# A change to a kernel

A Trainium2 kernel in raw Bass. Each change is traced through the code before it is run; then its result is given, and at the end why.

## The inputs

From the reference program:

~~~python
D_MODEL = 1024
BATCH = 1
SEQ = 256
DEPTH = 1
MLA_HEADS = 8
MLA_Q_RANK = 384
MLA_KV_RANK = 256
MLA_NOPE = 64
MLA_ROPE = 32
MLA_V = 64
MLA_SCALE = 1.0 / math.sqrt(MLA_NOPE + MLA_ROPE)
ROPE_THETA = 10000.0
FOX_HEADS = 8
FOX_DIM = 64
FOX_SCALE = 1.0 / math.sqrt(FOX_DIM)
D_FF = 2816
CONV_WIDTH = 3
BLOCK_Q = 128
EPS = 1e-6
N_ADA = 6
IN_SPLITS = (
    MLA_Q_RANK,
    MLA_KV_RANK,
    MLA_ROPE,
    FOX_HEADS * FOX_DIM,
    FOX_HEADS * FOX_DIM,
    FOX_HEADS * FOX_DIM,
    FOX_HEADS,
    D_MODEL,
    D_MODEL,
)
D_IN = sum(IN_SPLITS)
IN_OFFSETS = tuple(int(v) for v in np.cumsum(IN_SPLITS)[:-1])
D_MIX = D_MODEL
D_CONV = D_MIX // 2
D_ATTN = D_MIX - D_CONV
CONV_GROUPS = 8
HEAD_DIM = 64
V_DIM = 2 * HEAD_DIM
N_HEADS = D_ATTN // V_DIM
Q_WIDTH = N_HEADS * 2 * HEAD_DIM
D_IN_2 = 3 * D_CONV + 2 * Q_WIDTH + N_HEADS * V_DIM
Q_BLOCK = 128
N_EXPERT_GROUPS = 4
EXPERTS_PER_GROUP = 8
TOP_K = 2
D_EXPERT = D_MODEL // 2
_drawn_inputs = setup_inputs
def setup_inputs(seed=0):
    out = dict(first_inputs(seed))
    for name, value in second_inputs(seed + 1).items():
        if name != "x":
            out[name + "_2"] = value
    return out
def setup_inputs(seed=0):
    import zlib
    import numpy as np
    out = dict(_drawn_inputs(seed))
    spreads = {}
    factors = {'q_norm_g': 3.365,
     'kv_norm_g': 2.671,
     'conv_b': 3.641,
     'q_norm_g_2': 2.728,
     'k_norm_g_2': 3.502,
     'lambda_k2_2': 3.998,
     'conv_out_g_2': 11.115,
     'attn_subln_g_2': 12.358,
     'ffn_norm_g_2': 5.17}
    for name, (base, spread) in spreads.items():
        noise = np.random.default_rng([zlib.crc32(name.encode()), seed]).standard_normal(out[name].shape)
        drawn = base * np.exp(spread * noise) if base else spread * noise
        out[name] = __import__('jax').numpy.asarray(drawn.astype(out[name].dtype))
    for name, factor in factors.items():
        out[name] = (out[name] * factor).astype(out[name].dtype)
    return out
~~~

## The kernel

This version passes the check below. Parts that the changes do not touch are left out, as marked.

~~~python
import math
from contextlib import ExitStack
import numpy as np
import concourse.bass as bass
from concourse import mybir
F32 = mybir.dt.float32
F32R = mybir.dt.float32r
I32 = mybir.dt.int32
ALU = mybir.AluOpType
ACT = mybir.ActivationFunctionType
AX_X = mybir.AxisListType.X
P = 128
SEQ = 256
TT = SEQ // P
# ... lines 15 to 41 left out
FIRST_BANKS = (3, 1, 6, 7)
# ... lines 43 to 47 left out
Y_PASS = 4 * PAIRS + 2
# ... lines 49 to 153 left out
def two_pi_parts():
    parts, rest = [], 2 * math.pi
    for _ in range(3):
# ... lines 157 to 161 left out
def build(nc, t, out):
    ctx = ExitStack()
    sems = {}
    def S(name):
        if name not in sems:
            sems[name] = ctx.enter_context(nc.semaphore(name))
        return sems[name]
    def sb(name, shape, dt=F32):
        return ctx.enter_context(nc.sbuf_tensor(name, shape, dt))
    with ctx:
        ps = ctx.enter_context(nc.psum_tensor("ps", [P, 8, 512], F32))
# ... lines 173 to 212 left out
        ident = sb("ident", [P, P])
        tri_ones = sb("tri_ones", [P, 2 * P])
        tri, ones = tri_ones[:, 0:P], tri_ones[:, P:2 * P]
# ... lines 216 to 296 left out
        lsel, oh1, oh2, etmp, l2 = (rt(TT, EPG) for _ in range(5))
        m1, m2, wm, w1, w2 = (rt(TT) for _ in range(5))
# ... lines 299 to 316 left out
        hnH = aH[:, 0:8, :].rearrange("p a b -> p (a b)").rearrange("p (t d) -> p t d", t=TT)
        hnL = aL[:, 0:8, :].rearrange("p a b -> p (a b)").rearrange("p (t d) -> p t d", t=TT)
# ... lines 319 to 326 left out
        items, n_chunk, base_loaded, _ = dense_items()
# ... lines 328 to 362 left out
        def _(sp):
# ... lines 364 to 414 left out
            for i in range(6):
                tt, cs = i % 2, (slice(0, 512), slice(512, 768), slice(768, 1024))[i // 2]
                sp.wait_ge(S("y_sum"), n * Y_PASS + max(i - 1, 0))
# ... lines 418 to 420 left out
        def _(pool):
# ... lines 422 to 429 left out
            link(nc.gpsimd.memset(ident[:], 0.0))
            link(nc.gpsimd.affine_select(out=ident[:], in_=ident[:], compare_op=ALU.not_equal, fill=1.0, base=0,
# ... lines 432 to 475 left out
        def _(act):
# ... lines 477 to 788 left out
            for i in range(4):
# ... lines 790 to 792 left out
                nc.scalar.activation(hnH[:, tt, cs], ps[:, 4 + 2 * tt + hf, :], ACT.Copy).then_inc(S("hn_high"), 1)
                nc.scalar.activation(y_tok[tt][:, cs], ps[:, 4 + 2 * tt + hf, :], ACT.Copy).then_inc(S("y_sum"), 1)
            act.wait_ge(S("y_sum"), 4)
# ... lines 796 to 799 left out
            def gather_out(turn, i, bank):
                act.wait_ge(S("gathered"), turn * 4 + (i + 1))
                for kk in range(2):
                    g2 = ROW["ffn_g2"] + 2 * i + kk
                    ins = nc.scalar.activation(xg[:, 2 * i + kk, :], ps[:, bank, SEQ * kk:SEQ * kk + SEQ], ACT.Copy,
# ... lines 805 to 815 left out
            with act.Fori(0, n) as p:
                for i in range(4):
                    gather_out(p * TURNS, i, FIRST_BANKS[i])
# ... lines 819 to 861 left out
        def _(pe):
            def mm(o_, l, r, start, stop):
                return nc.tensor.matmul(o_, l, r, start=start, stop=stop, skip_group_check=True)
            def chunk(name, ci, xh, xl, by_token, banks=None, first=True, last=True, ready=None, between=None):
# ... lines 866 to 871 left out
                for kk in range(kn):
                    k = k0 + kk
                    if kk and between is not None:
# ... lines 875 to 877 left out
                    st, sp_ = first and k == 0, last and k == it["kn"] - 1
                    h = wh[:, c % CHUNKS, kk * n:(kk + 1) * n]
                    l = wl[:, c % CHUNKS, kk * n:(kk + 1) * n]
                    if by_token:
                        for tt in range(TT):
                            ts = slice(tt * P, tt * P + P)
                            o_ = ps[:, b0 + tt, 0:n]
                            mm(o_, xh[:, k, ts], h, st, False)
                            mm(o_, xl[:, k, ts], h, False, False)
                            ins = mm(o_, xh[:, k, ts], l, False, sp_)
                    else:
                        for m in range(n // P):
                            cs = slice(m * P, m * P + P)
                            o_ = ps[:, b0 + m // 2, 256 * (m % 2):256 * (m % 2) + 256]
                            mm(o_, h[:, cs], xh[:, k, :], st and m % 2 == 0, False)
                            mm(o_, h[:, cs], xl[:, k, :], False, False)
                            ins = mm(o_, l[:, cs], xh[:, k, :], False, sp_)
                ins.then_inc(S("chunk_used"), 1)
            def linear(name, xh, xl, by_token, banks=None, first=True, last=True, ready=None):
                for ci in range(len(IT[name]["chunks"])):
                    chunk(name, ci, xh, xl, by_token, banks, first, last, ready)
            def ada_part(third, i):
# ... lines 900 to 902 left out
                for kk in range(2):
                    k = 2 * i + kk
                    for q in range(4):
                        ins = mm(ps[32 * q:32 * q + 1, 7, :], cact[:, k:k + 1], w[:, kk, 512 * q:512 * q + 512],
                                 k == 0, k == KD - 1)
                ins.then_inc(S("ada_used"), 1)
            def ada_cols(name, c0):
# ... lines 910 to 912 left out
                for kk in range(it["kn"]):
                    k = it["srcs"][0][1] + kk
                    n = it["n"] // 4
                    for q in range(4):
                        ins = mm(ps[32 * q:32 * q + 1, 7, c0:c0 + n], cact[:, k:k + 1], w[:, kk, n * q:n * q + n],
                                 k == 0, k == KD - 1)
                ins.then_inc(S("ada_used"), 1)
            def turn_cols(i, c0, n):
                pe.wait_ge(S("ada_row"), i)
                for c in range(c0, c0 + n, P):
                    ins = nc.tensor.transpose(ps[:, 6, c:c + P], ada_row[:, c:c + P], ident[:])
                ins.then_inc(S("ada_turned"), 1)
            def ada_turn(n):
                pe.wait_ge(S("ada_row"), n)
                for s in range(4):
                    ins = nc.tensor.transpose(ps[:, 6, s * P:s * P + P], ada_row[:, s * P:s * P + P], ident[:])
                ins.then_inc(S("ada_turned"), 1)
            def norm_totals(n, bank, k0=0, k1=KD):
                rows_n = 2 if n == 2 else 1
                for k in range(k0, k1):
                    pe.wait_ge(S("norm_sq"), SQ_BASE[n] + k + 1)
                    for tt in range(TT):
                        ins = mm(ps[:, bank, rows_n * tt:rows_n * tt + rows_n], n_sq[:, k, tt * P:tt * P + P],
                                 gain_sq[:, k, :] if n == 2 else ones[:, 0:1], k == 0 and tt == 0, k == KD - 1)
                if k1 == KD:
                    ins.then_inc(S("norm_sum"), 1)
            def norm_spread(ready, count, src, bank, c0=0):
                pe.wait_ge(S(ready), count)
                for tt in range(TT):
                    ins = mm(ps[:, bank, c0 + tt * P:c0 + tt * P + P], src[:, tt:tt + 1].to_broadcast([P, P]), ident[:],
# ... lines 943 to 946 left out
            for k in range(KD):
                ins = mm(ps[:, 2 + k // 4, P * (k % 4):P * (k % 4) + P], cact[:, k:k + 1].to_broadcast([P, P]), ident[:],
# ... lines 949 to 955 left out
            def keep_warm(n):
                for _ in range(n):
                    mm(ps[:, IT["cq"]["acc"], 0:P], ones, ident[:], True, True)
# ... lines 959 to 979 left out
            for j in range(5):
                for tt in range(TT):
                    src = cqkv[:, tt, j * P:j * P + P]
                    ins = nc.tensor.transpose(ps[:, 4 + j // 2, 256 * (j % 2) + P * tt:256 * (j % 2) + P * tt + P], src, ident[:])
# ... lines 984 to 991 left out
            mm(ps[:, 6, 264:272], ones, logf[:, 0, :], False, False)
# ... lines 993 to 1009 left out
            for i in range(4):
                for src, bank, sem, free in ((q_tok, 4, "q_turned", "qT_out"), (k_tok, 6, "k_turned", "kT_out")):
                    if i >= 2:
                        pe.wait_ge(S(free), i - 1)
                    for hh in range(2):
                        for tt in range(TT):
                            c0 = 256 * hh + P * tt
                            ins = nc.tensor.transpose(ps[0:QK, bank + i % 2, c0:c0 + P], src[:, tt, 2 * i + hh, :], ident[:])
                    ins.then_inc(S(sem), 1)
            def fox_scores(a):
                if a >= 2:
                    pe.wait_ge(S("att_in"), a)
                for tt, (c0, n) in enumerate(((0, P), (P, 2 * P))):
# ... lines 1023 to 1025 left out
                    for i in range(2):
                        r = slice(64 * i, 64 * i + HEADS)
                        ins = mm(ps[:, 2 + i, c0:c0 + n], ident[r, 64 * i + a + i:64 * i + a + i + 1].to_broadcast([HEADS, P]),
# ... lines 1029 to 1040 left out
            def turn(a):
# ... lines 1042 to 1044 left out
                for i, c0 in enumerate((0, P, 2 * P)):
                    ins = nc.tensor.transpose(ps[:, 4, i * P:i * P + P], prob_of(a)[:, c0:c0 + P], ident[:])
# ... lines 1047 to 1098 left out
            for m in range(4):
                o_ = ps[:, it["acc"] + m // 2, 256 * (m % 2):256 * (m % 2) + 256]
                for kk in range(2):
                    h = wh[:, c % CHUNKS, kk * it["n"] + m * P:kk * it["n"] + m * P + P]
                    l = wl[:, c % CHUNKS, kk * it["n"] + m * P:kk * it["n"] + m * P + P]
                    mm(o_, h, hH[:, 6 + kk, :], False, False)
                    mm(o_, h, hL[:, 6 + kk, :], False, False)
                    ins = mm(o_, l, hH[:, 6 + kk, :], False, kk == 1)
# ... lines 1107 to 1129 left out
            for m in range(KD):
                o_ = ps[:, 4 + m // 2, 256 * (m % 2):256 * (m % 2) + 256]
                for kk in range(2):
                    h = wh[:, (it["c0"] + kk) % CHUNKS, m * P:m * P + P]
                    l = wl[:, (it["c0"] + kk) % CHUNKS, m * P:m * P + P]
                    mm(o_, h, aH[:, 8 + kk, :], False, False)
                    mm(o_, h, aL[:, 8 + kk, :], False, False)
                    ins = mm(o_, l, aH[:, 8 + kk, :], False, kk == 1)
# ... lines 1138 to 1157 left out
            def turn_in(src, bank, sem):
                for i in range(2):
                    for hh in range(2):
                        for tt in range(TT):
                            h = 2 * i + hh
                            ins = nc.tensor.transpose(ps[:, bank + i, 256 * hh + P * tt:256 * hh + P * tt + P],
                                                      src[:, tt, h * P:h * P + P], ident[:])
# ... lines 1165 to 1168 left out
            mm(ps[:, 0, 0:2], ones, lam[:, 0:2], True, True).then_inc(S("lam_steps"), 1)
# ... lines 1170 to 1186 left out
            def turn2(h):
# ... lines 1188 to 1190 left out
                for i, c0 in enumerate((0, P, 2 * P)):
                    ins = nc.tensor.transpose(ps[:, 4, i * P:i * P + P], prob_of(N1 + 2 * h)[:, c0:c0 + P], ident[:])
                ins.then_inc(S("diff_turned"), 1)
            def turn_o2(h):
# ... lines 1195 to 1197 left out
                for tt in range(TT):
                    ins = nc.tensor.transpose(ps[:, 5 - h % 2, P * tt:P * tt + P], o2[:, tt, h * P:h * P + P], ident[:])
# ... lines 1200 to 1223 left out
            pe.wait_ge(S("cg_out"), 2)
            chunk("bg", 0, hH, hL, False)
            values2(1)
            scores2(3)
            chunk("bg", 1, hH, hL, False)
            turn2(2)
            turn_o2(0)
            chunk("bg", 2, hH, hL, False)
            values2(2)
            turn2(3)
            chunk("bg", 3, hH, hL, False)
            values2(3)
            turn_o2(1)
            pe.wait_ge(S("att_in"), N1 + N2)
            it = IT["w2o_attn"]
            c = it["c0"]
            pe.wait_ge(S("chunk_low"), c + 1)
            pe.wait_ge(S("mix_low"), 1)
            for m in (4, 5, 6, 7, 0, 1, 2, 3):
                if m == 0:
                    pe.wait_ge(S("cy_ready"), 2)
                cs = slice(m * P, m * P + P)
                o_ = ps[:, m // 2, 256 * (m % 2):256 * (m % 2) + 256]
                mm(o_, wh[:, c % CHUNKS, cs], aH[:, 4, :], m % 2 == 0, False)
                mm(o_, wh[:, c % CHUNKS, cs], aL[:, 4, :], False, False)
                ins = mm(o_, wl[:, c % CHUNKS, cs], aH[:, 4, :], False, False)
            ins.then_inc(S("chunk_used"), 1)
            o_in = ("mix_low", [1, 2, 3, 4])
            turn_o2(2)
            chunk("w2o_attn", 1, aH[:, 4:8], aL[:, 4:8], False, 0, True, False, o_in)
            pe.wait_ge(S("cv_sq"), 1)
            pe.wait_ge(S("o2_out"), 3)
            for tt in range(TT):
                for m in range(4):
                    c0 = 8 * tt + 2 * m
                    ins = mm(ps[:, 6, c0:c0 + 2], csq[:, m, tt * P:tt * P + P], half_ind[:], tt == 0 and m == 0, True)
            ins.then_inc(S("cv_sum"), 1)
            turn_o2(3)
            chunk("w2o_attn", 2, aH[:, 4:8], aL[:, 4:8], False, 0, True, False, o_in)
            pe.wait_ge(S("cv_rstd"), 1)
            for m in range(4):
                for tt in range(TT):
                    for g in range(2):
                        c0 = 8 * tt + 2 * m + g
                        ins = mm(ps[64 * g:64 * g + 64, 6 + m // 2, 256 * (m % 2) + P * tt:256 * (m % 2) + P * tt + P],
                                 rstd[:, c0:c0 + 1].to_broadcast([P, 64]), ident[:], tt == 0 and m % 2 == 0, True)
            ins.then_inc(S("cv_bc"), 1)
            chunk("w2o_attn", 3, aH[:, 4:8], aL[:, 4:8], False, 0, True, False, o_in)
            for ci in range(3):
                chunk("w2o_conv", ci, aH, aL, False, 0, False, True, ("mix_low", [5, 6, 7, 8]))
            def router(k):
                pe.wait_ge(S("xT_ready"), XT_BASE[4] + max(k + 1, 2))
                for tt in range(TT):
                    ins = mm(lg[:, tt, :], xT[:, k, tt * P:tt * P + P], wr[:, k, :], k == 0 and tt == 0, k == KD - 1)
                return ins
            def turn_res(i):
                hf, tt = divmod(i, 2)
                for j in range(4):
                    ins = nc.tensor.transpose(ps[:, 4 + 2 * tt + hf, j * P:j * P + P],
                                              xT[:, 4 * hf + j, tt * P:tt * P + P], ident[:])
                ins.then_inc(S("res_turned"), 1)
            pe.wait_ge(S("router_scaled"), 1)
            pe.wait_ge(S("mixF"), 4)
            it = IT["w2o_conv"]
            c = it["c0"] + 3
            pe.wait_ge(S("chunk_low"), c + 1)
            pe.wait_ge(S("mix_low"), 8)
            for m in range(KD):
                cs = slice(m * P, m * P + P)
                o_ = ps[:, m // 2, 256 * (m % 2):256 * (m % 2) + 256]
                mm(o_, wh[:, c % CHUNKS, cs], aH[:, 3, :], False, False)
                mm(o_, wh[:, c % CHUNKS, cs], aL[:, 3, :], False, False)
                ins = mm(o_, wl[:, c % CHUNKS, cs], aH[:, 3, :], False, True)
                if m % 2:
                    ins.then_inc(S("chunk_used" if m == KD - 1 else "w2o_bank"), 1)
                if m in (3, 5):
                    router(m - 3)
                    router(m - 2)
            for k in range(4, KD):
                ins = router(k)
# ... lines 1304 to 1309 stand in the diff
            mm(ps[:, 2, 32:64], ones_r, s0, False, False)
# ... lines 1311 to 1325 stand in the diff
                    mm(ps[:, 5, 256:259], pick[:, tt, P * r:P * r + P], comb[:, tt, pair, :], tt == 0, tt == TT - 1)
                for tt in range(TT):
                    ins = nc.tensor.transpose(ps[:, 5, P * tt:P * tt + P], pick[:, tt, P * r:P * r + P], ident[:])
                ins.then_inc(S("pick_turned"), 1)
            def gate_or_up(p, part, q):
                for half in range(2):
                    u = GATE_AT[q] + 2 * part + half
                    pe.wait_ge(*unit_loaded(u, p))
                    w = unit(u)
                    for kk in range(4):
                        k = 4 * half + kk
                        if part == 0 and q % 2 == 0 and k % 2 == 0:
                            pe.wait_ge(S("xg_out"), p * (4 * TURNS) + (2 * q + k // 2 + 1))
                        for j in range(2):
                            c0 = 64 * (2 * (q % 2) + j)
                            ins = mm(ps[64 * j:64 * j + 64, part, :], xg[:, k, c0:c0 + 64],
                                     w[:, 2048 * j + 512 * kk:2048 * j + 512 * kk + 512], k == 0, k == KD - 1)
                    ins.then_inc(S("unit_used"), 1)
            def down(p, q, hf, bank):
                pe.wait_ge(*unit_loaded(DOWN_AT[q] + hf, p))
                w = unit(DOWN_AT[q] + hf)
                for k in range(4):
                    for j in range(2):
                        ins = mm(ps[64 * j:64 * j + 64, bank, :], eactT[:, k, 64 * j:64 * j + 64],
                                 w[:, 2048 * j + 512 * k:2048 * j + 512 * k + 512], k == 0, k == 3)
                ins.then_inc(S("unit_used"), 1)
            def put(q, tt, c0, n, bank):
                r = slice(P * tt, P * tt + P)
                mm(ps[:, bank, 0:n], pickT[:, q % 2, r], eH[:, c0:c0 + n], True, False)
                mm(ps[:, bank, 0:n], pickT[:, q % 2, r], eL[:, c0:c0 + n], False, True).then_inc(S("e_put"), 1)
            def puts(p, q):
                pe.wait_ge(S("pickT_out"), p * PAIRS + (q + 1))
                if q:
                    pe.wait_ge(S("y_sum"), p * Y_PASS + (4 * q + 4))
                for hf in range(2):
                    pe.wait_ge(S("e_low"), p * E_PASS + (2 * q + hf + 1))
                    for tt in range(TT):
                        put(q, tt, 512 * hf, 512, (3, 6, 4, 7)[2 * hf + tt])
            def turn_act(p, q):
                pe.wait_ge(S("e_act"), p * PAIRS + (q + 1))
                for f in range(4):
                    ins = nc.tensor.transpose(ps[:, 2, f * P:f * P + P], eact[:, f * P:f * P + P], ident[:])
                ins.then_inc(S("e_turned"), 1)
            pe.wait_ge(S("npass_ready"), 1)
# ... lines 1370 to 1379 stand in the diff
                    y_sum = p * Y_PASS + (4 * q - 4)
                    gathers = q % 2 and q < PAIRS - 1
                    def next_slots():
                        pe.wait_ge(S("pickT_out"), pair + 1)
                        slots_of(parity if q % 2 else (q // 2) % 2, 1 - q % 2, q + 1)
                    if q == 1:
                        pe.wait_ge(S("e_silu"), pair)
                    gate_or_up(p, 0, q)
                    if q == 0:
                        pe.wait_ge(S("sel"), 2)
                        slots_of(0, 0, 0)
                    elif q == 1:
                        turn_act(p, 0)
                        pe.wait_ge(S("pickT_out"), pair)
                        slots_of(0, 1, 1)
                    else:
                        puts(p, q - 2)
                    gate_or_up(p, 1, q)
                    if gathers:
                        pe.wait_ge(S("pick_half"), turn * 2 + 2)
                        for i in range(2):
                            if q > 1:
                                pe.wait_ge(S("y_sum"), y_sum + (2 * i + 2))
                            gather(parity, i, 6 + i)
                    if q:
                        pe.wait_ge(S("e_actT"), pair)
                        for hf in range(2):
                            if q > 1:
                                pe.wait_ge(S("y_sum"), y_sum + (2 * hf + 1))
                            down(p, q - 1, hf, 3 + hf)
                            if hf == 0 and q < PAIRS - 1:
                                next_slots()
                            if gathers:
                                pe.wait_ge(S("xg_out"), turn * 4 + (hf + 1))
                                gather(parity, 2 + hf, 6 + hf)
                        turn_act(p, q)
                puts(p, PAIRS - 2)
                pe.wait_ge(S("e_actT"), p * PAIRS + PAIRS)
                down(p, PAIRS - 1, 0, 0)
                for quarter in range(2):
                    if quarter == 0:
                        pe.wait_ge(*unit_loaded(PER_PASS - 1, p))
                    else:
                        pe.wait_ge(S("quarter_loaded"), p * 16 + 16)
                    w = unit(PER_PASS - 1)[:, 2048 * quarter:2048 * quarter + 2048]
                    for k in range(4):
                        for j in range(2):
                            ins = mm(ps[64 * j:64 * j + 64, 1 + quarter, 0:256], eactT[:, k, 64 * j:64 * j + 64],
                                     w[:, 1024 * j + 256 * k:1024 * j + 256 * k + 256], k == 0, k == 3)
                    ins.then_inc(S("unit_used" if quarter else "quarter_done"), 1)
                    if quarter == 0:
                        pe.wait_ge(S("e_low"), p * E_PASS + (2 * PAIRS - 1))
                        pe.wait_ge(S("pickT_out"), p * PAIRS + PAIRS)
                        pe.wait_ge(S("y_sum"), p * Y_PASS + (4 * PAIRS))
                        for tt in range(TT):
                            put(PAIRS - 1, tt, 0, 512, 3 + tt)
                for quarter in range(2):
                    pe.wait_ge(S("e_low"), p * E_PASS + (2 * PAIRS + quarter))
                    for tt in range(TT):
                        put(PAIRS - 1, tt, 512 + 256 * quarter, 256, (6, 7, 0, 5)[2 * quarter + tt])
                pe.wait_ge(S("y_sum"), p * Y_PASS + (Y_PASS + 4))
        @block.vector
        def _(dve):
            chain = [0]
            V = nc.vector
            def link(ins):
                chain[0] += 1
                ins.then_inc(S("dve_chain"), 1)
                dve.wait_ge(S("dve_chain"), chain[0])
            def split(name, a=0, b=None):
                it = IT[name]
                for ci in range(a, len(it["chunks"]) if b is None else b):
                    c = it["c0"] + ci
                    dve.wait_ge(S("chunk_high"), c + 1)
                    src, n = raw_chunk(it, ci)
                    V.tensor_tensor(wl[:, c % CHUNKS, 0:n], src, wh[:, c % CHUNKS, 0:n].bitcast(F32), ALU.subtract)\
                        .then_inc(S("chunk_low"), 1)
            def done(name):
                dve.wait_ge(S("chunk_used"), IT[name]["c1"])
            def mean_sq(dst, src, width, sem):
                V.tensor_scalar(dst, src, 1.0 / width, EPS, ALU.mult, ALU.add).then_inc(S(sem), 1)
            def norm_mean(n, count, bank):
                rows_n = 2 if n == 2 else 1
                dve.wait_ge(S("norm_sum"), count)
                cols = ps[:, bank, 0:rows_n * TT].rearrange("p (t r) -> p r t", t=TT)
# ... lines 1465 to 1929 left out
                                ps[:, IT["cg"]["acc"] + i, :].rearrange("p (a b) -> p a b", a=2),
                                cz[:, 2 * i:2 * i + 2, :], ALU.mult).then_inc(S("cg_out"), 1)
            logits_in(N1 + 4)
            logits_in(N1 + 5)
            mean_o2(0)
            split("bg", 2, 3)
            scale_o2(0)
            diffs(2)
            logits_in(N1 + 6)
            logits_in(N1 + 7)
            mean_o2(1)
            split("bg", 3)
            scale_o2(1)
            diffs(3)
            taps(1)
            low_o2(0)
            split("w2o_attn", 0, 1)
            taps(2)
            done("bg")
            for i in range(2):
                v = cy[:, 2 * i:2 * i + 2, :]
                V.tensor_tensor(v, v, ps[:, IT["bg"]["acc"] + i, :].rearrange("p (a b) -> p a b", a=2), ALU.mult)\
                    .then_inc(S("cy_ready"), 1)
            mean_o2(2)
            split("w2o_attn", 1, 2)
            low_o2(1)
            scale_o2(2)
            mean_o2(3)
            split("w2o_attn", 2, 3)
            low_o2(2)
            scale_o2(3)
            dve.wait_ge(S("cv_sum"), 1)
            mean_sq_of(ms, ps[:, 6, :], 8, D_CONV // 8, "cv_ms")
            split("w2o_attn", 3)
            low_o2(3)
            split("w2o_conv", 0, 2)
            dve.wait_ge(S("cv_bc"), 1)
            for m in range(4):
                V.scalar_tensor_tensor(out=cy[:, m, :], in0=cy[:, m, :],
                                       scalar=colT[:, ROW["conv_out_g2"] + m:ROW["conv_out_g2"] + m + 1],
                                       in1=ps[:, 6 + m // 2, 256 * (m % 2):256 * (m % 2) + 256],
                                       op0=ALU.mult, op1=ALU.mult).then_inc(S("mixF"), 1)
            for m in range(4):
                dve.wait_ge(S("mix_high"), N_HEADS2 + m + 1)
                V.tensor_tensor(aL[:, m, :], cy[:, m, :], aH[:, m, :].bitcast(F32), ALU.subtract).then_inc(S("mix_low"), 1)
            split("w2o_conv", 2)
            V.tensor_copy(eL[:, 640:640 + 2 * P], tri_ones[:]).then_inc(S("mixF"), 1)
            for m in range(KD):
                if m == KD - 2:
                    done("w2o_conv")
                elif m % 2 == 0:
                    dve.wait_ge(S("w2o_bank"), m // 2 + 1)
                V.tensor_tensor(xT[:, m, :], ps[:, m // 2, 256 * (m % 2):256 * (m % 2) + 256], xT[:, m, :], ALU.add)\
                    .then_inc(S("xT_ready"), 1)
            def low_tokens(i):
                hf, tt = divmod(i, 2)
                cs = slice(512 * hf, 512 * hf + 512)
                dve.wait_ge(S("hn_high"), i + 1)
                dve.wait_ge(S("y_sum"), i + 1)
                V.tensor_tensor(hnL[:, tt, cs], y_tok[tt][:, cs], hnH[:, tt, cs].bitcast(F32), ALU.subtract)\
                    .then_inc(S("hn_low"), 1)
            gl = lg[:, :, 0:GROUPS]
            def wide(v, n):
                return v.unsqueeze(2).to_broadcast([P, TT, n])
            dve.wait_ge(S("logits"), 1)
            link(V.tensor_reduce(gmax, gl, AX_X, ALU.max))
            link(V.tensor_tensor(gtmp, gl, wide(gmax, GROUPS), ALU.is_equal))
            link(V.tensor_tensor(gtmp, gtmp, desc[:, 0:GROUPS].unsqueeze(1).to_broadcast([P, TT, GROUPS]), ALU.mult))
            link(V.tensor_reduce(wm, gtmp, AX_X, ALU.max))
            link(V.tensor_tensor(goh, gtmp, wide(wm, GROUPS), ALU.is_equal))
            gw = goh.unsqueeze(3).to_broadcast([P, TT, GROUPS, EPG])
            link(V.tensor_tensor(gprod, lg[:, :, GROUPS:LG].rearrange("p t (g e) -> p t g e", g=GROUPS), gw, ALU.mult))
            link(V.tensor_reduce(lsel, gprod.rearrange("p t g e -> p t e g"), AX_X, ALU.add))
            link(V.tensor_tensor(beats, lsel.unsqueeze(2).to_broadcast([P, TT, EPG, EPG]),
                                 lsel.unsqueeze(3).to_broadcast([P, TT, EPG, EPG]), ALU.is_gt))
            link(V.tensor_tensor(beats, beats, later[:].unsqueeze(1).to_broadcast([P, TT, EPG, EPG]), ALU.mult))
            V.tensor_reduce(lost, beats, AX_X, ALU.add)
            link(V.tensor_reduce(kept, beats.rearrange("p t a b -> p t b a"), AX_X, ALU.add))
            link(V.scalar_tensor_tensor(out=lost, in0=lost, scalar=float(EPG - 2), in1=kept, op0=ALU.add, op1=ALU.subtract))
            desc_b = desc[:].unsqueeze(1).to_broadcast([P, TT, EPG])
# ... lines 2010 to 2017 stand in the diff
                                      sel[:, tt].rearrange("p g e -> p (g e)").bitcast(F32), ALU.mult)
            link(ins)
            link(V.tensor_reduce(npass_f[0:1, 0:1], ps[0:1, 2, 64:96], AX_X, ALU.max))
            link(V.tensor_scalar(npass[0:1, 1:2], npass_f[0:1, 0:1], float(CAP - 1), None, ALU.add))
            V.tensor_scalar(npass[0:1, 0:1], npass[0:1, 1:2], int(math.log2(CAP)), None, ALU.arith_shift_right)\
                .then_inc(S("npass_ready"), 1)
            def pick_tokens(e0, parity):
                for tt in range(TT):
                    V.tensor_tensor(pick_in[parity][:, tt, :].rearrange("p (e s) -> p e s", e=PER_IT),
                                    slot_no[:].unsqueeze(1).to_broadcast([P, PER_IT, CAP]),
# ... lines 2028 to 2034 stand in the diff
            V.scalar_tensor_tensor(out=oh1, in0=lost, scalar=2.0, in1=desc_b, op0=ALU.add, op1=ALU.is_equal)
            link(V.scalar_tensor_tensor(out=oh2, in0=lost, scalar=1.0, in1=desc_b, op0=ALU.add, op1=ALU.is_equal))
            V.tensor_reduce(m1, lsel, AX_X, ALU.max)
            link(V.tensor_tensor(l2, oh2, lsel, ALU.mult))
            link(V.tensor_reduce(m2, l2, AX_X, ALU.add))
            V.tensor_tensor(ed, m2, m1, ALU.subtract).then_inc(S("e_shift"), 1)
            dve.wait_ge(S("norm_rstd"), 5)
            for tt in range(TT):
                V.tensor_copy(comb[:, tt, :, 2], rstd[:, tt:tt + 1].to_broadcast([P, PAIRS]))
            dve.wait_ge(S("g_exp"), 1)
            link(V.tensor_reduce(gsum, gexp, AX_X, ALU.add))
            link(V.reciprocal(ggate, gsum))
            link(V.tensor_tensor(ggate, ggate, rstd[:, 0:TT], ALU.mult))
            dve.wait_ge(S("e_exp"), 1)
            link(V.tensor_scalar(w1, ed_e, 1.0, None, ALU.add))
            link(V.reciprocal(w1, w1))
            link(V.tensor_tensor(w2, ed_e, w1, ALU.mult))
            V.tensor_tensor(oh1, oh1, wide(w1, EPG), ALU.mult)
            link(V.tensor_tensor(oh2, oh2, wide(w2, EPG), ALU.mult))
            link(V.tensor_tensor(oh1, oh1, oh2, ALU.add))
            link(V.tensor_tensor(oh1, oh1, wide(ggate, EPG), ALU.mult))
            for tt in range(TT):
                ins = V.tensor_tensor(comb[:, tt].rearrange("p (g a) c -> p g a c", g=GROUPS)[:, :, :, 0:2],
                                      oh1[:, tt].rearrange("p (a c) -> p a c", c=2).unsqueeze(1)
                                      .to_broadcast([P, GROUPS, EPG // 2, 2]),
                                      goh[:, tt].unsqueeze(2).unsqueeze(3).to_broadcast([P, GROUPS, EPG // 2, 2]), ALU.mult)
            ins.then_inc(S("sel"), 1)
            dve.wait_ge(S("y_sum"), 4)
            dve.wait_ge(S("npass_ready"), 1)
            n = dve.value_load(npass[0:1, 0:1], min_val=1, max_val=SEQ // CAP)
            with dve.Fori(0, n) as p:
                def add_put(at, tt, c0, n, bank):
                    v = y_tok[tt][:, c0:c0 + n]
                    dve.wait_ge(S("e_put"), p * Y_PASS + (at + 1))
                    dve.wait_ge(S("y_sum"), p * Y_PASS + (at + 1))
                    V.tensor_tensor(v, v, ps[:, bank, 0:n], ALU.add).then_inc(S("y_sum"), 1)
                def low_out(at, c0, n, bank):
                    dve.wait_ge(S("e_high"), p * E_PASS + (at + 1))
                    cs = slice(c0, c0 + n)
                    V.tensor_tensor(eL[:, cs], ps[:, bank, 0:n], eH[:, cs].bitcast(F32), ALU.subtract).then_inc(S("e_low"), 1)
                def add_puts(q):
                    for i in range(4):
                        hf, tt = divmod(i, 2)
                        add_put(4 * q + i, tt, 512 * hf, 512, (3, 6, 4, 7)[i])
                for q in range(PAIRS):
                    pair = p * PAIRS + q
                    if q >= 2:
                        add_puts(q - 2)
                    dve.wait_ge(S("w_out"), pair + 1)
                    dve.wait_ge(S("e_silu"), pair + 1)
                    dve.wait_ge(S("unit_used"), p * PER_PASS + (GATE_AT[q] + 4))
                    V.scalar_tensor_tensor(out=eact, in0=sg, scalar=w_slot[:, 0:1], in1=ps[:, 1, :], op0=ALU.mult, op1=ALU.mult)\
                        .then_inc(S("e_act"), 1)
                    if q % 2 == 0 and q < PAIRS - 2:
                        turn = q // 2 + 1
                        dve.wait_ge(S("pick_turned"), pair + 1)
                        pick_tokens(turn * PER_IT, turn % 2)
                    if q:
                        low_out(2 * q - 2, 0, 512, 3)
                        low_out(2 * q - 1, 512, 512, 4)
                add_puts(PAIRS - 2)
                low_out(2 * PAIRS - 2, 0, 512, 0)
                low_out(2 * PAIRS - 1, 512, 256, 1)
                for tt in range(TT):
                    add_put(4 * PAIRS - 4 + tt, tt, 0, 512, 3 + tt)
                low_out(2 * PAIRS, 768, 256, 2)
                for i in range(4):
                    quarter, tt = divmod(i, 2)
                    add_put(4 * PAIRS - 2 + i, tt, 512 + 256 * quarter, 256, (6, 7, 0, 5)[i])
                V.tensor_scalar(slot_no[:], slot_no[:], float(CAP), None, ALU.add).then_inc(S("slot_next"), 1)
                dve.wait_ge(S("slot_next"), p + 1)
                pick_tokens(0, 0)
def kernel(**inputs):
    import concourse.bacc as bacc
    from concourse.bass_utils import run_bass_kernel_spmd
    nc = bacc.Bacc("TRN2", target_bir_lowering=False, num_devices=1, dynamic_dma_scratch_size=1024)
    given = {k: np.asarray(v) for k, v in inputs.items()}
    def flat(name):
        if name == "w_ada_T":
            return given["w_ada"].reshape(given["w_ada"].shape[-2:]).T
# ... lines 2115 to 2128 left out
    items, _, _, total = dense_items()
# ... lines 2130 to 2153 left out
~~~

## The check

Each version is built for the chip and then run in the instruction-level simulator with its race detector on. The run must end, and the outputs must be finite and agree with the reference within bounds. A version can fail by a data race, a semaphore race, a deadlock, NaN or inf, wrong values, a read of memory that it has not written, or a refusal by the build. The simulator fills memory that was never written with NaN and refuses most reads of bytes that still belong to an earlier tile. The race detector takes semaphore waits and drains, with what follows from them, as order. Queue order serves between TensorE's matmuls and transposes, except in the row-tile case below; on another engine it does not order a compute instruction's write after an earlier compute instruction's read, whatever the distance. It also counts as data races, when nothing orders them, two engines on one PSUM bank and 32-partition quadrant, reads included; two matmuls from different row tiles of one tiling mode into one bank and quadrant; and two Pool instructions in which different Q7 cores both read or both write the same 16 partitions, the cores being counted from each operand's start partition. A wait on an engine's compute instruction covers its earlier compute instructions. Most reads of SBUF or PSUM bytes last written under another tensor's name are refused, padding included.

## Change 1, to the kernel above

~~~diff
--- before.py
+++ after.py
@@ -1304,6 +1304,10 @@
             ins.then_inc(S("logits"), 1)
             for i in range(4):
                 turn_res(i)
+            def stay_awake(n):
+                for _ in range(n):
+                    mm(ps[:, 3, 0:P], ones, ident[:], True, True)
+            stay_awake(6)
             pe.wait_ge(S("sel"), 1)
             s0, s1 = (sel[:, tt].rearrange("p g e -> p (g e)") for tt in range(TT))
             mm(ps[:, 2, 0:32], tri_r, s0, True, True)
@@ -1311,15 +1315,18 @@
             mm(ps[:, 2, 32:64], tri_r, s1, False, True)
             mm(ps[0:1, 2, 64:96], ones_r[:, 0:1], s0, False, False)
             mm(ps[0:1, 2, 64:96], ones_r[:, 0:1], s1, False, True).then_inc(S("places"), 1)
-            def gather(parity, i, bank):
+            stay_awake(7)
+            def gather_part(parity, i, bank, tokens, first):
                 pick = pick_in[parity]
                 for kk in range(2):
                     k = 2 * i + kk
-                    o_ = ps[:, bank, 256 * kk:256 * kk + 256]
                     for tt in range(TT):
-                        mm(o_, hnH[:, tt, k * P:k * P + P], pick[:, tt, :], kk == 0 and tt == 0, False)
-                        ins = mm(o_, hnL[:, tt, k * P:k * P + P], pick[:, tt, :], False, tt == TT - 1)
-                ins.then_inc(S("gathered"), 1)
+                        ins = mm(ps[:, bank, 256 * kk:256 * kk + 256], tokens[:, tt, k * P:k * P + P], pick[:, tt, :],
+                                 first and kk == 0 and tt == 0, not first and tt == TT - 1)
+                return ins
+            def gather(parity, i, bank):
+                gather_part(parity, i, bank, hnH, True)
+                gather_part(parity, i, bank, hnL, False).then_inc(S("gathered"), 1)
             def slots_of(parity, r, pair):
                 pick = pick_in[parity].bitcast(F32)
                 for tt in range(TT):
@@ -1370,10 +1377,13 @@
             n = pe.value_load(npass[0:1, 0:1], min_val=1, max_val=SEQ // CAP)
             with pe.Fori(0, n) as p:
                 pe.wait_ge(S("pick_half"), p * (2 * TURNS) + 2)
-                for i in range(4):
-                    if i % 2 == 0:
-                        pe.wait_ge(S("hn_low"), i + 2)
-                    gather(0, i, FIRST_BANKS[i])
+                for two in (range(0, 2), range(2, 4)):
+                    pe.wait_ge(S("hn_high"), two[1] + 1)
+                    for i in two:
+                        gather_part(0, i, FIRST_BANKS[i], hnH, True)
+                    pe.wait_ge(S("hn_low"), two[1] + 1)
+                    for i in two:
+                        gather_part(0, i, FIRST_BANKS[i], hnL, False).then_inc(S("gathered"), 1)
                 for q in range(PAIRS):
                     pair = p * PAIRS + q
                     turn, parity = p * TURNS + (q // 2 + 1), (q // 2 + 1) % 2
@@ -2010,8 +2020,7 @@
             link(V.tensor_tensor(etmp, lost, desc_b, ALU.is_lt))
             V.tensor_tensor(sel, etmp.unsqueeze(2).to_broadcast([P, TT, GROUPS, EPG]), gw, ALU.mult).then_inc(S("sel"), 1)
             V.tensor_tensor(gtmp, gl, wide(gmax, GROUPS), ALU.subtract).then_inc(S("g_shift"), 1)
-            for i in range(2):
-                low_tokens(i)
+            low_tokens(0)
             dve.wait_ge(S("places"), 1)
             for tt in range(TT):
                 ins = V.tensor_tensor(posm[:, tt, 0:EXPERTS], ps[:, 2, 32 * tt:32 * tt + 32],
@@ -2028,7 +2037,7 @@
                                     posm[:, tt, e0:e0 + PER_IT].unsqueeze(2).to_broadcast([P, PER_IT, CAP]), ALU.is_equal)\
                         .then_inc(S("pick_half"), 1)
             pick_tokens(0, 0)
-            for i in range(2, 4):
+            for i in range(1, 4):
                 low_tokens(i)
             dve.wait_ge(S("row_sq"), 2)
             mean_sq(ms[:, 0:TT], ssq[:, 0:TT], D, "norm_ms")
~~~

### Trace

1. Hunks in order.
 - PE, after the `logits` increment and the four `turn_res`: defines `stay_awake(n)`, which matmuls `ones` by `ident` into `ps[:, 3, 0:P]`, and calls it with 6.
 - PE, after `places`: `stay_awake(7)`. `gather` is split into `gather_part(parity, i, bank, tokens, first)`, high tokens first, then low.
 - PE, loop top: for i = 0,1 and then 2,3, the wait is on `hn_high` (2, 4), then high parts, then `hn_low` (2, 4), then low parts with `gathered`. Banks are `FIRST_BANKS = (3, 1, 6, 7)`.
 - DVE: only `low_tokens(0)` stays before the `places` wait.
 - DVE: `low_tokens(1..3)` follow `pick_tokens(0, 0)`.

2. `stay_awake(6)` and bank 3. The last other-engine readers of bank 3 on the printed lines are the DVE adds for m = 6, 7, `V.tensor_tensor(xT[:, m, :], ps[:, m // 2, ...` with `xT_ready`. Does PE write bank 3 before they end? `router(7)` runs first with `pe.wait_ge(S("xT_ready"), XT_BASE[4] + max(k + 1, 2))`, which is base + 8, so all eight adds are complete. Closed by that wait.

3. Could `lg` sit in bank 3, so that `start=True` there clears its bits or collides with DVE reads of the logits? Its definition is left out, but the printed lines restrict it. `router(0)` runs after m = 3, with `k == 0 and tt == 0` as start, while banks 2 and 3 still hold open w2o sums (m = 4..7 come with start False). A start in bank 3 there would wipe the bits of those sums, because the Trainium skill's PSUM page says a first matmul clears the whole 2 KiB bank on the quadrants written. The wait for at least 2 `xT_ready` counts fits bank 0. So `lg` is not in bank 3.

4. Operands of `stay_awake`: `ones` and `ident[:]` are the fp32 operands of the earlier `keep_warm`, K = 128 and 128 columns, into PSUM. Legal, and written long before. `tri_ones` is still read by DVE late (`V.tensor_copy(eL[:, 640:...], tri_ones[:])`), and two reads do not conflict.

5. `stay_awake(7)` writes bank 3 while DVE reads bank 2 for `posm` and `npass_f`: different banks. ACT at that time reads banks 4 to 7. The next writer of bank 3 is gather 0, on PE with all 128 rows, so there are no separate row tiles and TensorE queue order serves. Its first matmul has start True, so the junk is overwritten.

6. Arithmetic of the split gather. High pass: kk = 0, tt = 0 has start True and clears the bank; kk = 0, tt = 1 adds; kk = 1, tt = 0 finds clear bits and overwrites; tt = 1 adds. Low pass: all start False, stop at tt = 1; every column has its bit set, so the lows add. The sum has the same eight products per bank as before. For i = 0, 1 two banks are open at once, but they are distinct (3 and 1), so no bits are shared. Values hold. The later calls through `gather` also yield the same sums.

7. Data readiness of the operands. `two[1] + 1` is 2 and then 4. Gathers 0, 1 use k = 0..3, columns 0..511, which are hf = 0, tokens i = 0, 1: `hn_high` 2 covers them. Gathers 2, 3 use k = 4..7, hf = 1, i = 2, 3: `hn_high` 4. Lows match with `hn_low` 2 and 4. Later passes meet these counts at once.

8. Deadlock from moving `low_tokens(1)`? `pick_tokens(0, 0)` no longer waits on it; PE's wait for `hn_low` 2 needs only `low_tokens(0)` and `low_tokens(1)`, which wait on ACT's `hn_high` and `y_sum`, fed by `turn_res`. PE issued `turn_res` earlier. No cycle.

9. The removed ordering. Old code waited `hn_low` 4 before writing banks 6 and 7. `low_tokens(3)` does `dve.wait_ge(S("hn_high"), i + 1)` and `dve.wait_ge(S("y_sum"), i + 1)`, so `hn_low` 4 also meant `y_sum` 4. The new code starts the high parts of gathers 2 and 3 on `hn_high` 4 alone. What else reads banks 6 and 7?
 ACT's loop, per i, reads `ps[:, 4 + 2 * tt + hf, :]` twice: first into `hnH` with `hn_high`, then into `y_tok[tt][:, cs]` with `y_sum`. With hf, tt = divmod(i, 2) as in `turn_res`: i = 0 bank 4, i = 1 bank 6, i = 2 bank 5, i = 3 bank 7.
 Bank 6: both reads of i = 1 precede the `hn_high` increment of i = 3, and a wait on a compute instruction covers its engine's earlier compute instructions. Ordered.
 Bank 7: `hn_high` reaches 4 when the first read of i = 3 ends. The second read, into `y_tok[1][:, 512:1024]`, is issued after it and signals only `y_sum` = 4.

10. Does any other PE wait in pass 0 imply `y_sum` 4 before `gather_part(0, 3, 7, hnH, True)`?
 - `pick_half` 2 comes from DVE after `low_tokens(0)`, which waits `y_sum` 1 only.
 - `npass_ready` follows `places`, with no ACT wait beyond that.
 - `sel` 1 and `places` precede both.
 - `hn_low` 2, between the two halves, carries `y_sum` 2 from `low_tokens(1)`.
 - `pe.wait_ge(S("hn_high"), 4)` carries the ACT instructions up to the first read of i = 3.
 - `hn_low` 4 comes only after the high parts of i = 2 and i = 3.
 DVE's own `y_sum` 4 wait, before its loop, feeds nothing PE waits on here. So PE's write of bank 7 and ACT's read of bank 7 for `y_tok` are unordered, over the same bank and all four quadrants.

11. Is it excused by time? Gather 2's four matmuls stand between, but no wait does. The Trainium skill states that a TensorE write and a ScalarE read on one bank and quadrant at once is a collision, and that synchronisation must go by bank. The hidden ACT lines 790 to 792 sit before the two reads; nothing there can make a later read precede `hn_high`.

12. Weighing: values, build, readiness and liveness close. One fault stands: bank 7 is overwritten by the high part of gather 3 while ACT's last copy into `y_tok` may still be reading it. A check by order finds it on every schedule in pass 0. The forecast is a data race on PSUM bank 7.

Verdict before the run: it fails with a data race (chance of passing: 5 in 100).

### Result

The version failed with a data race.

~~~text
PsumBankConflict: PSUM bank conflict (core 0): PE WRITE(ps) and the earlier Activation READ(ps) both use PSUM bank 7, partitions 0-31, and nothing orders them: the earlier instruction is Activation instruction #449 and engine PE is only synchronized with Activation instructions through #448.
Prior Instruction I-1721 : ACT Activation out=[dt.float32@y_tok1_set+512:[[1024, 128], [1, 512]]] in=[dt.float32@ps_set+3584:[[4096, 128], [1, 512]], 0, 1, 0] func=ActivationFunctionType.Copy  update:S[y_sum]++1
Current Instruction I-6700 :  PE Matmult out=[dt.float32@ps_set+3584:[[4096, 128], [1, 256]]] in=[dt.float32r@pick0_set:[[512, 128], [1, 256]], dt.float32r@aH_set+768:[[3072, 128], [1, 128]]] start_tensor_calc=True stop_tensor_calc=False tile_size=(128, 128) tile_position=(0, 0) 
~~~

## Trying a fix

Steps 9 and 10 found this. Activation #449, updating `y_sum` with input at ps+3584 (bank 7), is ACT's last copy; PE is synchronized only through #448, covered by `hn_high` 4. Gather 3's high part needs `y_sum` 4 first; gather 2's needs nothing more.

~~~diff
--- before.py
+++ after.py
@@ -1381,4 +1381,6 @@
                     pe.wait_ge(S("hn_high"), two[1] + 1)
                     for i in two:
+                        if i == 3:
+                            pe.wait_ge(S("y_sum"), 4)
                         gather_part(0, i, FIRST_BANKS[i], hnH, True)
                     pe.wait_ge(S("hn_low"), two[1] + 1)
~~~

`y_sum` 4 comes with ACT's second read of bank 7, so PE's first write there is ordered after it. ACT reaches that count without the gathers, so no cycle appears. DVE's later `y_sum` increments follow its own wait for 4, and later passes start above 4, so the count should be race-free. The split sums and other banks already traced clean; the remaining risk is a fault hidden behind this one. Chance of passing: 92 in 100.

The patched version passed the check.

The run confirms that `y_sum` 4 ahead of gather 3's high part gives the missing order; the patched version was not run on a chip. The patch cures the fault and keeps the split and both `stay_awake` calls. It gives up only starting gather 3's high part before ACT's second read of bank 7 ends; gather 2's high part still starts on `hn_high` 4.

## Why change 1 failed

The rule is the checker's: two engines on one PSUM bank and quadrant need an order, reads included. The Trainium skill's PSUM page states the same hazard.

Before the change, `pe.wait_ge(S("hn_low"), i + 2)` gave 4 ahead of banks 6 and 7, and `low_tokens(3)` waits for `y_sum` 4, so the order was implied.

On a chip. The hazard is there too: if the accesses overlap, the page gives `PSUM_COLLISION` and mostly wrong read data. Whether they overlap in time was not run.

The trace in hindsight. The forecast was right. Steps 9 and 10 decided it: the two ACT reads per turn were separated, bank 7 was computed, and each remaining PE wait was shown not to carry `y_sum` 4. Both hold.

Step 9 took hf and tt from `turn_res`, because the ACT assignment is left out; `y_tok1_set+512` and `ps_set+3584` confirm tt = 1, hf = 1. Step 3 ruled `lg` out of bank 3 by inference, its definition being left out. Since the patched version passes the check with both `stay_awake` calls and the split sums, the doubts of steps 2 to 8 raise no fault there; timing on a chip stays not run.

To carry over. When a consumer is moved to an earlier semaphore, list every access that the old wait covered by implication: here `hn_low` also carried the second ACT read of the PSUM bank, which `hn_high` does not. Then check that each access by another engine to the same PSUM bank and quadrant is still ordered, by what remains or by an added wait.
